# A change to a kernel

A Trainium2 kernel in raw Bass. Each change is traced through the code before it is run; then its result is given, and at the end why.

## The inputs

From the reference program:

~~~python
D_MODEL = 1024
BATCH = 1
SEQ = 512
DEPTH = 1
HEAD_DIM = 64
H_A = 8
H_B = 8
G_B = 2
R_B = H_B // G_B
H_TOT = H_A + H_B
D_A = H_A * HEAD_DIM
D_B = H_B * HEAD_DIM
D_MIX = D_A + D_B
D_KV_B = G_B * HEAD_DIM
DILATED = ((128, 1), (512, 4), (2048, 16))
CMP_LEN = 32
CMP_STRIDE = 16
CMP_HIDDEN = 256
SLC_BLOCK = 64
SLC_TOPK = 16
SLC_LOCAL = 2
WIN = 512
N_BUCKETS = 32
MAX_DIST = 2048
BLOCK_Q = 128
LN_EPS = 1e-5
NEG = -1e30
ALPHA = (2 * DEPTH) ** 0.25
BETA = (8 * DEPTH) ** -0.25
IN_SIZES = (D_A, D_A, D_A, D_A, D_B, 6 * D_KV_B, 3 * H_B, D_B)
IN_OFFSETS = tuple(int(v) for v in np.cumsum(IN_SIZES)[:-1])
D_IN = sum(IN_SIZES)
kernel_name = 'hymba_dilated_nsa_deepnorm_adaln'
_drawn_inputs = setup_inputs
def setup_inputs(seed: int = 0) -> dict:
    key = jax.random.key(seed)
    ks = jax.random.split(key, 12)
    f32 = jnp.float32
    col_scale = jnp.concatenate([
        jnp.ones(2 * D_A, f32), jnp.full((D_A,), BETA, f32), jnp.ones(D_A + D_B, f32),
        jnp.tile(jnp.repeat(jnp.array([1.0, BETA], f32), D_KV_B), 3),
        jnp.ones(3 * H_B + D_B, f32)])
    return {
        'x': jax.random.normal(ks[0], (BATCH, SEQ, D_MODEL), f32),
        'c': jax.random.normal(ks[1], (BATCH, D_MODEL), f32),
        'w_in': jax.random.normal(ks[2], (DEPTH, D_MODEL, D_IN), f32) * D_MODEL ** -0.5 * col_scale,
        'w_out': jax.random.normal(ks[3], (DEPTH, D_MIX, D_MODEL), f32) * D_MIX ** -0.5 * BETA,
        'cmp_pe': 0.02 * jax.random.normal(ks[4], (DEPTH, 2, CMP_LEN, HEAD_DIM), f32),
        'cmp_w1': jax.random.normal(ks[5], (DEPTH, 2, CMP_LEN * HEAD_DIM, CMP_HIDDEN), f32) * (CMP_LEN * HEAD_DIM) ** -0.5,
        'cmp_w2': jax.random.normal(ks[6], (DEPTH, 2, CMP_HIDDEN, HEAD_DIM), f32) * CMP_HIDDEN ** -0.5,
        'w_ada': jax.random.normal(ks[7], (DEPTH, D_MODEL, 3 * D_MODEL), f32) * 0.1 * D_MODEL ** -0.5,
        'b_ada': 0.01 * jax.random.normal(ks[8], (DEPTH, 3 * D_MODEL), f32),
        'ln_g': 1.0 + 0.01 * jax.random.normal(ks[9], (DEPTH, D_MODEL), f32),
        'ln_b': 0.01 * jax.random.normal(ks[10], (DEPTH, D_MODEL), f32),
        'rel_bias': 0.1 * jax.random.normal(ks[11], (N_BUCKETS, H_TOT), f32),
    }
def setup_inputs(seed=0):
    import zlib
    import numpy as np
    out = dict(_drawn_inputs(seed))
    spreads = {}
    factors = {'c': 2.878,
     'cmp_pe': 8.0,
     'cmp_w1': 4.375,
     'cmp_w2': 3.263,
     'w_ada': 2.789,
     'b_ada': 8.0,
     'ln_g': 5.688,
     'ln_b': 5.839,
     'rel_bias': 8.0}
    for name, (base, spread) in spreads.items():
        noise = np.random.default_rng([zlib.crc32(name.encode()), seed]).standard_normal(out[name].shape)
        drawn = base * np.exp(spread * noise) if base else spread * noise
        out[name] = __import__('jax').numpy.asarray(drawn.astype(out[name].dtype))
    for name, factor in factors.items():
        out[name] = (out[name] * factor).astype(out[name].dtype)
    return out
~~~

## The kernel

This version passes the check below. Parts that the changes do not touch are left out, as marked.

~~~python
from contextlib import ExitStack
import numpy as np
import concourse.bass as bass
from concourse import mybir
F32 = mybir.dt.float32
F32R = mybir.dt.float32r
ACT = mybir.ActivationFunctionType
ALU = mybir.AluOpType
AX = mybir.AxisListType
P = 128
SEQ = 512
D = 1024
NT = SEQ // P
KT = D // P
HD = 64
# ... lines 16 to 24 left out
QA, KA, VA, ZA, QB, KVB, GB, ZB = 0, 512, 1024, 1536, 2048, 2560, 3328, 3352
W1ST = GB + 24 - KVB
PAIRS = 8
CW = 384
# ... lines 29 to 38 stand in the diff
    return [("att", c, h, 0, i) for h in range(2) for i in range(NT)]
LAG_T = 3
LAG_V = 4
UNITS = [u for c in range(PAIRS) for u in units_of(c)]
NU = len(UNITS)
UBASE = [sum(len(units_of(b)) for b in range(c)) for c in range(PAIRS + 1)]
GROUP = []
# ... lines 46 to 49 left out
def group_last(m):
    return m + 1 == NU or GROUP[m + 1] != GROUP[m]
def evacs(n, on_act):
    return sum(evac_on_act(m) == on_act for m in range(n + 1))
def iters(s):
# ... lines 55 to 63 stand in the diff
    for s in range(1, 7):
# ... lines 65 to 69 left out
RAW = raw_order()
RAWI = {u: n for n, u in enumerate(RAW)}
# ... lines 72 to 90 left out
def build(nc, x, c_in, w_in, w_out, cmp_pe, cmp_w1, cmp_w2, w_ada, b_ada, ln_g, ln_b, rel_bias, consts, scratch, out):
    with ExitStack() as ctx:
        def sb(name, cols, dt=F32, parts=P):
            return ctx.enter_context(nc.sbuf_tensor(name, [parts, cols], dt))
        def sem(name):
            return ctx.enter_context(nc.semaphore(name))
        w_hi = sb("w_hi", KT * W1ST, F32R)
        w_lo = sb("w_lo", KT * W1ST, F32R)
        raw = sb("raw", NRAW * RAWC)
        with nc.sbuf_tensor("x_tok", [P, NT * D], F32) as x_tok_t:
# ... lines 101 to 108 left out
        vb = sb("vb", NT * 4 * 65)
        va = sb("va", 2 * NT * 2 * 65)
# ... lines 111 to 115 left out
        et = sb("et", 1024)
        tmp = sb("tmp", 512)
# ... lines 118 to 125 left out
        ident = sb("ident", P)
# ... lines 127 to 137 left out
        gates = small[:, 104:200]
# ... lines 139 to 146 left out
        hiv = h_hi[:, :].rearrange("p (k t) -> p k t", k=KT)
        lov = h_lo[:, :].rearrange("p (k t) -> p k t", k=KT)
        xT = os_[:, :].rearrange("p (k t) -> p k t", k=KT)
        bt = os_[:, 0:2 * 16 * 62].rearrange("p (v k n) -> p v k n", v=2, k=16)
        OS = os_[:, :].rearrange("p (t d) -> p t d", t=NT)
        Z = z[:, :].rearrange("p (t d) -> p t d", t=NT)
# ... lines 153 to 159 stand in the diff
        W2 = w2[:, :].rearrange("p (v j d) -> p v j d", v=2, j=2)
# ... lines 161 to 163 left out
        G = gates.rearrange("p (t b h) -> p t b h", t=NT, b=3)
# ... lines 165 to 175 left out
        def split_at(w, u):
            kind, a, b = u
# ... lines 178 to 190 left out
        def chunk(w, c, k, a, b):
            o = (c % 2) * KT * CW + k * CW
            return w[:, o + a:o + b]
        ps = ctx.enter_context(nc.psum_tensor("ps", [P, 4096], F32))
        def bank(b, a=0, n=512):
            return ps[:, 512 * b + a:512 * b + a + n]
# ... lines 197 to 203 stand in the diff
        t_in = [sem(f"t_in{b}") for b in range(2)]
# ... lines 205 to 219 left out
        lo_set = sem("lo_set")
# ... lines 221 to 226 stand in the diff
        bt_set = sem("bt_set")
# ... lines 228 to 233 left out
        pj = sem("pj")
        pj_act = sem("pj_act")
        pj_dve = sem("pj_dve")
        qk_done = sem("qk_done")
# ... lines 238 to 243 left out
        pv_done = sem("pv_done")
        og_set = sem("og_set")
        add_done = sem("add_done")
        gated = sem("gated")
# ... lines 248 to 267 left out
        def raw_free(eng, n):
            kind, a, b = RAW[n]
# ... lines 270 to 280 left out
        def evacuated(eng, n):
# ... lines 282 to 288 stand in the diff
        block = ctx.enter_context(nc.Block())
        @block.sync
        def _(sp):
            sp.dma_start(onehot, consts[:, 0:TROW]).then_inc(small_in, 16)
            sp.dma_start(rel[N_B:N_B + 2, :], consts[N_B:N_B + 2, TROW:TROW + 16]).then_inc(small_in, 16)
            sp.dma_start(rel[0:N_B, :], rel_bias).then_inc(small_in, 16)
            sp.dma_start(cT, c_in.rearrange("o (p k) -> (o p) k", k=KT)).then_inc(small_in, 16)
            sp.dma_start(ba_row, b_ada[:, 0:2 * D].rearrange("o (j q) -> (o j) q", q=P)).then_inc(small_in, 16)
            sp.dma_start(pe_row, cmp_pe.rearrange("v (k r) d -> (v k) (r d)", r=2)).then_inc(small_in, 16)
            def load_ada(g):
                if g >= 2:
                    sp.wait_ge(ada_acc, g - 1)
                for half in range(2):
                    k4 = slice(4 * half, 4 * half + 4)
                    for s in range(2):
                        src = w_ada[:, s * D + 256 * g:s * D + 256 * (g + 1)].rearrange("(p k) f -> p k f", k=KT)
                        sp.dma_start(ada[:, g % 2, s, k4, :], src[:, k4, :]).then_inc(ada_in[g % 2][half], 16)
            def load_raw(n):
                if n >= NRAW:
                    raw_free(sp, n - NRAW)
                kind, a, b = RAW[n]
                d, s = slot(n), raw_in[n % NRAW]
                if kind == "p1":
                    sp.dma_start(d.rearrange("p (k f) -> p k f", k=2),
                                 w_in[2 * a * P:2 * (a + 1) * P, KVB:KVB + W1ST]
# ... lines 314 to 320 stand in the diff
                elif kind == "w1":
                    k0, k1 = W1PARTS[b]
                    sp.dma_start(d[:, 0:(k1 - k0) * CMP_HID].rearrange("p (k f) -> p k f", f=CMP_HID),
                                 cmp_w1[a, k0 * P:k1 * P, :].rearrange("(k p) f -> p k f", p=P)).then_inc(s, 16)
                elif kind == "gate":
                    sp.dma_start(d[:, 0:D], w_ada[:, 2 * D:3 * D].rearrange("(p k) f -> p k f", k=KT)[:, a, :])\
                        .then_inc(s, 16)
                else:
                    sp.dma_start(d[:, 0:D], w_out[a * P:(a + 1) * P, :]).then_inc(s, 16)
            def load_tables(c):
                if c >= 2:
                    sp.wait_ge(lg_set, UBASE[c - 1])
# ... lines 333 to 341 stand in the diff
            load_raw(2)
            load_ada(3)
            load_raw(3)
            sp.dma_start(W2, cmp_w2.rearrange("v (j p) d -> p v j d", p=P)).then_inc(w2_in, 16)
            sp.wait_ge(trow_ev, 1)
            sp.dma_start(scratch, trow).then_inc(trow_out, 16)
            sp.wait_ge(trow_out, 16)
# ... lines 349 to 351 left out
            for s in range(PAIRS + 1):
                if 2 <= s < PAIRS:
                    load_tables(s)
                last = RAWI[{0: ("w1", 1, 2), 7: ("wo", 2, 0), 8: ("wo", 7, 0)}.get(s, ("ch", s + 1, 1))]
# ... lines 356 to 377 left out
        def _(pool):
# ... lines 379 to 412 left out
            def group_adds(n):
                kind, c, h, br, i = UNITS[n]
                if kind == "att" and c < 4:
                    r = GROUP[n]
                    pool.wait_ge(og_set, r + 1)
                    col = D // 2 + P * c + HD * h
                    if adds[0]:
                        pool.wait_ge(add_done, adds[0])
                    nc.gpsimd.tensor_tensor(OS[:, :, col:col + HD], OS[:, :, col:col + HD],
# ... lines 422 to 436 stand in the diff
            split_lo(("ch", 0, 0))
            split_lo(("ch", 0, 1))
            n = 0
            for s in range(PAIRS + 1):
                for j in range(iters(s)):
                    if s < 4 and j == iters(s) // 2:
# ... lines 443 to 446 left out
                    if s >= 1:
# ... lines 448 to 453 stand in the diff
                    group_adds(m)
            pool.wait_ge(ln_in, 48)
            for t in range(NT):
                pool.wait_ge(norm_set, t + 1)
                nc.gpsimd.tensor_tensor(yt[:, t % 2, :], yt[:, t % 2, :], lng, ALU.mult).then_inc(pool_step, 1)
                pool.wait_ge(pool_step, 5 + t)
                nc.gpsimd.tensor_tensor(yt[:, t % 2, :], yt[:, t % 2, :], lnb, ALU.add).then_inc(aff_set, 1)
        @block.scalar
        def _(act):
            def split_hi(u):
                src = raw_landed(act, u)
                kind, a, b = u
                if kind == "ch" and a == 0:
                    act.wait_ge(p1_used, 4)
                elif kind == "ch" and a == 1:
                    act.wait_ge(p1_used, KT)
                elif kind == "ch":
                    act.wait_ge(pj, 3 * (a - 1))
                elif kind == "wo":
                    act.wait_ge(pj, 21 if a < 3 else 24)
                n = width(u)
                nc.scalar.activation(split_at(w_hi, u), src[:, 0:n], ACT.Copy).then_inc(hi_set, 1)
            def q_or_k_hi(src, tile0, tile1, scale, s, n, backwards):
                for a, dst in ((0, tile0), (1, tile1)):
                    o = src[HD * a:HD * (a + 1), :]
                    if backwards:
                        o, dst = blocks(o)[:, :, ::-1], blocks(dst)
# ... lines 481 to 504 stand in the diff
                    .then_inc(kdup[c % 2], 16)
            def probs(n):
                kind, c, h, br, i = UNITS[n]
                act.wait_ge(lg_set, n + 1)
                if kind == "cmp":
                    v = lg[:, 512 * (n % 4):512 * (n % 4) + 256]
                    nc.scalar.activation(v, v, ACT.Exp, scale=-1.0).then_inc(ex_set, 1)
                else:
                    v = lg[:, 512 * (n % 4):512 * (n % 4) + P * (i + 1)]
                    nc.scalar.activation(v, v, ACT.Exp, bias=mn[:, n % 8:n % 8 + 1], scale=-1.0).then_inc(ex_set, 1)
            def evac(n):
                kind, c, h, br, i = UNITS[n]
# ... lines 517 to 526 left out
            for g in range(4):
                split_hi(("p1", g, 0))
                act.wait_ge(ss_set, g + 1)
                for k in (2 * g, 2 * g + 1):
                    act.wait_ge(xt_dve if k % 2 else xt_act, k // 2 + 1)
                    act.wait_ge(x_tr, KT)
                    nc.scalar.activation(hiv[:, k, :], xT[:, k, :], ACT.Identity, bias=ss[:, k:k + 1],
                                         scale=ss[:, 8 + k:9 + k]).then_inc(hhi_set, 1)
            split_hi(("ch", 0, 0))
            split_hi(("ch", 0, 1))
            act.wait_ge(p1_used, KT)
            act.wait_ge(consts_set, 8)
            for b in range(2):
                nc.scalar.activation(VB[:, 2 * b:2 * b + 2, :, :, 0:HD].rearrange("p t b g d -> p t (b g) d"),
                                     bank(b).rearrange("p (t c d) -> p t c d", t=2, c=4), ACT.Copy)\
# ... lines 542 to 548 stand in the diff
            def hidden_exp(v):
                act.wait_ge(w1_used, 3 * (v + 1))
                if v:
                    act.wait_ge(hs_set, 1)
# ... lines 553 to 559 stand in the diff
                        probs(n)
# ... lines 561 to 571 stand in the diff
                    if s == 0 and j == 2:
                        hidden_exp(0)
                    if s == 0 and j == 4:
# ... lines 575 to 577 left out
                        nc.scalar.activation(KC[0:HD, 0, :, 0:N_CMP], src, ACT.Copy)
# ... lines 579 to 587 stand in the diff
            for t in range(NT + 1):
                if t < NT:
# ... lines 590 to 592 left out
                    nc.scalar.activation(OTh[:, t % 2, :, :].rearrange("p k t -> p (k t)"), ps[:, 2048:3072],
                                         ACT.Copy, scale=0.5).then_inc(ot_hi, 1)
                if t >= 1:
# ... lines 596 to 598 left out
                    nc.scalar.activation(yt[:, (t - 1) % 2, :], yt[:, (t - 1) % 2, :], ACT.Identity,
                                         bias=nmr[:, t - 1:t], scale=rstd[:, t - 1:t]).then_inc(norm_set, 1)
        @block.vector
        def _(dve):
            steps = [0]
            def link(ins):
                steps[0] += 1
                ins.then_inc(dve_step, 1)
                dve.wait_ge(dve_step, steps[0])
# ... lines 608 to 614 left out
            def ada_sums(g):
                dve.wait_ge(ada_in[g % 2][0], 32 * (g // 2 + 1))
                if g == 0:
                    dve.wait_ge(small_in, 96)
                if g >= 1:
                    dve.wait_ge(ada_red, g)
                a = acc[:, :].rearrange("p (s f) -> p s f", s=2)
                for k in range(KT):
                    src = ada[:, g % 2, :, k, :]
                    if k == 4:
                        dve.wait_ge(ada_in[g % 2][1], 32 * (g // 2 + 1))
                    if k == 0:
                        ins = nc.vector.tensor_scalar(a, src, cT[:, 0:1], None, ALU.mult)
                    else:
                        ins = nc.vector.scalar_tensor_tensor(out=a, in0=src, scalar=cT[:, k:k + 1], in1=a,
                                                             op0=ALU.mult, op1=ALU.add)
                    if k < KT - 1:
                        link(ins)
                    else:
                        ins.then_inc(ada_acc, 1)
            def shift_scale(g):
# ... lines 636 to 638 left out
                nc.vector.tensor_tensor(sv, bank(7, 64 + 4 * g, 4).rearrange("p (s k) -> p s k", s=2),
                                        ba.rearrange("p (s k) -> p s k", s=2)[:, :, 2 * g:2 * g + 2],
                                        ALU.add).then_inc(ss_set, 1)
            def h_low(k):
                dve.wait_ge(hhi_set, k + 1)
                link(nc.vector.tensor_scalar(xT[:, k, :], xT[:, k, :], ss[:, 8 + k:9 + k], ss[:, k:k + 1],
# ... lines 645 to 654 stand in the diff
                h_low(2 * g)
                h_low(2 * g + 1)
                if g < 3:
                    ada_sums(g + 1)
            def blocks_of(v):
                for par in range(2):
                    for g in range(2):
# ... lines 662 to 665 left out
                        ins = nc.vector.tensor_tensor(bt[HD * par:HD * (par + 1), v, :, N_CMP * g:N_CMP * (g + 1)],
                                                      src, pe, ALU.add)
                ins.then_inc(bt_set, 1)
            def low(dst, src, hi, scale, backwards):
                if backwards:
                    dst, src, hi = blocks(dst), blocks(src)[:, :, ::-1], blocks(hi)
                return nc.vector.scalar_tensor_tensor(out=dst, in0=src, scalar=scale, in1=hi.bitcast(F32),
                                                      op0=ALU.mult, op1=ALU.subtract)
            dve.wait_ge(p1_used, KT)
            blocks_of(0)
            for br in range(2):
                dve.wait_ge(kb_hi, br + 1)
# ... lines 678 to 685 stand in the diff
                                    ALU.mult).then_inc(g_set, 1)
            dve.wait_ge(g_set, 1)
            def hidden(v):
                dve.wait_ge(he_set, v + 1)
                link(nc.vector.tensor_scalar(HE, HE, 1.0, None, ALU.add))
                link(nc.vector.reciprocal(HE, HE))
                for jj in range(2):
                    hb = bank(T_BANK + jj, 0, 62)
                    if v == 0:
                        ins = nc.vector.tensor_tensor(HS[:, jj, :], hb, HE[:, jj, :], ALU.mult)
                    else:
                        for r in range(2):
                            ins = nc.vector.tensor_tensor(HSV[:, jj, :, r, 0:N_CMP],
                                                          hb.rearrange("p (g n) -> p g n", g=2),
# ... lines 700 to 735 stand in the diff
                if n >= 4:
                    dve.wait_ge(tr_done, n - 3)
                if kind == "cmp":
# ... lines 739 to 770 left out
            def group_end(n):
# ... lines 772 to 783 left out
                if c < 4:
# ... lines 785 to 787 left out
                    dst = tmp[:, 256 * (adds[0] % 2):256 * (adds[0] % 2) + 256].rearrange("p (t d) -> p t d", t=NT)
                    adds[0] += 1
                    r = rc[:, 4:8]
                else:
                    dst = OS[:, :, P * (c - 4) + HD * h:P * (c - 4) + HD * (h + 1)]
                    r = rc[:, 0:4]
                nc.vector.tensor_tensor(dst, o[:, :, 0:HD], r.unsqueeze(2).to_broadcast([P, NT, HD]),
                                        ALU.mult).then_inc(og_set, 1)
            def gate_sums(u):
                src = raw_landed(dve, u)[:, 0:D]
                k = u[1]
                if k == 0:
                    ins = nc.vector.tensor_scalar(gacc[:, :], src, cT[:, 0:1], None, ALU.mult)
                else:
                    dve.wait_ge(gate_used, k)
                    ins = nc.vector.scalar_tensor_tensor(out=gacc[:, :], in0=src, scalar=cT[:, k:k + 1],
                                                         in1=gacc[:, :], op0=ALU.mult, op1=ALU.add)
# ... lines 805 to 811 stand in the diff
                        logits(n)
# ... lines 813 to 815 left out
                            evac(n - LAG_T)
# ... lines 817 to 825 stand in the diff
                    if s == 0 and j == 2:
                        hidden(0)
                    if s == 0 and j == 4:
                        dve.wait_ge(kc_hi, 1)
                        src = bank(7)[0:HD, 0:62].rearrange("p (g n) -> p g n", g=2)
                        for half in (0, HD):
                            ins = nc.vector.scalar_tensor_tensor(
# ... lines 833 to 835 left out
                    if s == 0 and j == 5:
                        hidden(1)
                        dve.wait_ge(cmp2, 2)
                        for g in range(2):
                            for r in range(2):
# ... lines 841 to 849 stand in the diff
            for m in range(NU - LAG_V - 1, NU):
# ... lines 851 to 854 left out
            nc.vector.scalar_tensor_tensor(out=et[:, :], in0=ps[:, 0:1024], scalar=1.0, in1=bgate, op0=ALU.add,
                                           op1=ALU.add).then_inc(g1_set, 1)
            dve.wait_ge(g1_set, 1)
            for t in range(NT + 1):
# ... lines 859 to 864 left out
                if t >= 1:
# ... lines 866 to 879 left out
                    nc.vector.tensor_scalar(mv[:, 1:2], mv[:, 1:2], LN_EPS, None, ALU.add).then_inc(var_set, 1)
# ... lines 881 to 887 left out
        def _(pe):
# ... lines 889 to 891 left out
            mm(ps[0:16, 2560:2560 + TROW - 512], rel, onehot[:, 512:TROW], start=True, stop=True).then_inc(pre_tr, 1)
# ... lines 893 to 900 stand in the diff
                for t in range(NT):
                    ins = nc.tensor.transpose(bank(k % 4, P * t, P), x_tok[:, t, P * k:P * (k + 1)], ident[:, :])
                ins.then_inc(x_tr, 1)
            def three(dst, ah, al, bh, bl, start, stop, shared=False):
                mm(dst, ah, bh, start=start, stop=False, skip_group_check=shared)
                mm(dst, ah, bl, start=False, stop=False, skip_group_check=shared)
# ... lines 907 to 912 stand in the diff
                    pe.wait_ge(ss_set, g)
# ... lines 914 to 923 left out
            for g in range(4):
                pe.wait_ge(hi_set, g + 1)
                pe.wait_ge(lo_set, g + 1)
                for k in (2 * g, 2 * g + 1):
                    pe.wait_ge(hhi_set, k + 1)
                    pe.wait_ge(hlo_set, k + 1)
                    last = k == KT - 1
                    for b, a in ((2, 0), (3, 128), (4, 256), (5, 512)):
                        three(bank(b), col(w_hi, k, a, a + P), col(w_lo, k, a, a + P), hiv[:, k, :], lov[:, k, :],
                              k == 0, last)
# ... lines 934 to 962 stand in the diff
                        ins = three(bank(t % 2), chunk(w_hi, c, k, P * e, P * e + P),
# ... lines 964 to 975 stand in the diff
                a, b = quantum(s, j)
# ... lines 977 to 994 left out
            def compress2(v):
                pe.wait_ge(hs_set, v + 1)
                if v == 0:
                    pe.wait_ge(w2_in, 16)
                    pe.wait_ge(ss_set, 4)
# ... lines 1000 to 1006 stand in the diff
# ... lines 1007 to 1009 left out
            def scores(n):
                kind, c, h, br, i = UNITS[n]
                if n < 2:
                    pe.wait_ge(bt_set, 2)
# ... lines 1014 to 1020 stand in the diff
                b = S_BANK + n % 2
                if kind == "cmp":
                    for i in range(NT):
                        for h in range(2):
                            qt = QS[:, c % 2, h, P * i:P * (i + 1)]
# ... lines 1026 to 1035 left out
            def turn(n):
                kind, c, h, br, i = UNITS[n]
# ... lines 1038 to 1054 left out
            def values(n):
                kind, c, h, br, i = UNITS[n]
                evacuated(pe, n)
                gi = GROUP[n]
                if n == 0 or GROUP[n - 1] != gi:
# ... lines 1060 to 1066 stand in the diff
                src = pt[:, 512 * (n % 2):512 * (n % 2) + 512]
                if kind == "cmp":
                    for i in range(NT):
                        ins = mm(bank(b, P * i, P), src[0:HD, P * i:P * (i + 1)], vc[:, P * (c // 2):P * (c // 2 + 1)],
# ... lines 1071 to 1080 stand in the diff
                    if s >= 1:
                        scores(n)
                    if s < PAIRS:
                        project(s, j)
                    if s == 0:
                        compress1(j // 3, j % 3)
                        if j == 3:
                            compress2(0)
# ... lines 1089 to 1095 stand in the diff
                            mm(bank(1), ones[:, :], gacc[:, 512:1024], start=True, stop=True).then_inc(grow, 1)
# ... lines 1097 to 1105 left out
            pe.wait_ge(gated, PAIRS)
# ... lines 1107 to 1174 left out
~~~

## The check

Each version is built for the chip and then run in the instruction-level simulator with its race detector on. The run must end, and the outputs must be finite and agree with the reference within bounds. A version can fail by a data race, a semaphore race, a deadlock, NaN or inf, wrong values, a read of memory that it has not written, or a refusal by the build. The simulator fills memory that was never written with NaN and refuses most reads of bytes that still belong to an earlier tile.

## Change 1, to the kernel above

~~~diff
--- before.py
+++ after.py
@@ -29,10 +29,18 @@
 RAWC = 2 * W1ST
 NRAW = 3
 TROW = 640
-def pieces(c):
-    if c < 4:
-        return (QB + P * c, ZA + P * c, ZB + P * c)
-    return (KA + P * (c - 4), QA + P * (c - 4), VA + P * (c - 4))
+CHUNKS = (
+    ((QB, ZA, ZB), (("q", 0, 0), ("z", 0, 0), ("z", 0, 1))),
+    ((QB + P, ZA + P, ZB + P), (("q", 1, 0), ("z", 1, 0), ("z", 1, 1))),
+    ((QB + 2 * P, ZA + 2 * P, ZB + 2 * P), (("q", 2, 0), ("z", 2, 0), ("z", 2, 1))),
+    ((QB + 3 * P, VA, VA + P), (("q", 3, 0), ("v", 0, 0), ("v", 0, 1))),
+    ((KA, QA, KA + P), (("k", 4, 0), ("q", 4, 0), ("k", 5, 0))),
+    ((QA + P, VA + 2 * P, VA + 3 * P), (("q", 5, 0), ("v", 1, 0), ("v", 1, 1))),
+    ((KA + 2 * P, QA + 2 * P, KA + 3 * P), (("k", 6, 0), ("q", 6, 0), ("k", 7, 0))),
+    ((QA + 3 * P, ZA + 3 * P, ZB + 3 * P), (("q", 7, 0), ("z", 3, 0), ("z", 3, 1))),
+)
+TILES = [t for _, ts in CHUNKS for t in ts]
+TILE = {t: n for n, t in enumerate(TILES)}
 def units_of(c):
     if c < 4:
         return [("cmp", c, 0, 0, 0)] + [("att", c, h, br, i) for h in range(2) for br in range(2) for i in range(NT)]
@@ -55,9 +63,17 @@
     return 6 if s == 0 else len(units_of(s - 1))
 def quantum(s, j):
     return 3 * j / iters(s), 3 * (j + 1) / iters(s)
-def tile_ends(s, j):
+def ended(s, j, lag):
+    j -= lag
+    while j < 0:
+        s -= 1
+        if s < 0:
+            return []
+        j += iters(s)
+    if s >= PAIRS:
+        return []
     a, b = quantum(s, j)
-    return [e for e in range(3) if a <= e + 1 - 1e-3 < b]
+    return [3 * s + e for e in range(3) if a <= e + 1 - 1e-3 < b]
 def raw_order():
     r = [("p1", g, 0) for g in range(4)] + [("ch", 0, 0), ("ch", 0, 1)]
     r += [("w1", 0, 0), ("w1", 0, 1), ("ch", 1, 0), ("w1", 0, 2), ("w1", 1, 0), ("ch", 1, 1), ("w1", 1, 1), ("w1", 1, 2)]
@@ -153,7 +169,7 @@
         K = kk[:, :].rearrange("p (s a l t) -> p s a l t", s=2, a=2, l=2)
         QS = qs[:, :].rearrange("p (s h t) -> p s h t", s=2, h=2)
         VB = vb[:, :].rearrange("p (t b g d) -> p t b g d", t=NT, b=2, g=2)
-        VAv = va[:, :].rearrange("p (s t h d) -> p s t h d", s=2, t=NT, h=2)
+        VAv = [w[:, :].rearrange("p (s t h d) -> p s t h d", s=2, t=NT, h=2) for w in (va, vb)]
         T = tb_[:, :].rearrange("p (s h x) -> p s h x", s=2, h=2)
         Tc = tc[:, :].rearrange("p (s i h n) -> p s i h n", s=2, i=NT, h=2)
         KC = kc[:, :].rearrange("p (l g n) -> p l g n", l=2, g=2)
@@ -197,7 +213,7 @@
         S_BANK, T_BANK, O_BANK = 2, 4, 6
         small_in = sem("small_in")
         w2_in = sem("w2_in")
-        x_in = sem("x_in")
+        x_in = [sem(f"x_in{half}") for half in range(2)]
         ada_in = [[sem(f"ada_in{b}{half}") for half in range(2)] for b in range(2)]
         raw_in = [sem(f"raw_in{b}") for b in range(NRAW)]
         trow_out = sem("trow_out")
@@ -221,6 +237,7 @@
         p1_used = sem("p1_used")
         tok_ev = sem("tok_ev")
         gb_exp = sem("gb_exp")
+        gb_tr = sem("gb_tr")
         g_set = sem("g_set")
         kb_hi = sem("kb_hi")
         kb_lo = sem("kb_lo")
@@ -282,7 +299,7 @@
             on_act = evac_on_act(n)
             eng.wait_ge(ev_act if on_act else ev_dve, evacs(n, on_act))
         def act_tiles(t):
-            return sum(not (m >= 12 and m % 3 == 2) for m in range(t + 1))
+            return sum(TILES[m][0] != "v" for m in range(t + 1))
         def store(sp, t):
             sp.wait_ge(aff_set, t + 1)
             sp.dma_start(out[0, t * P:(t + 1) * P, :], yt[:, t % 2, :]).then_inc(out_done[t % 2], 16)
@@ -314,7 +331,7 @@
                                  .rearrange("(k p) f -> p k f", p=P)).then_inc(s, 16)
                 elif kind == "ch":
                     dv = d[:, 0:4 * CW].rearrange("p (k f) -> p k f", k=4)
-                    for m, col in enumerate(pieces(a)):
+                    for m, col in enumerate(CHUNKS[a][0]):
                         sp.dma_start(dv[:, :, m * P:(m + 1) * P],
                                      w_in[4 * b * P:4 * (b + 1) * P, col:col + P]
                                      .rearrange("(k p) f -> p k f", p=P)).then_inc(s, 16)
@@ -333,9 +350,11 @@
                 h0 = H_A + 2 * c if c < 4 else 2 * (c - 4)
                 src = bass.AP(scratch.tensor, h0 * TROW, [[1, P], [TROW, 2], [1, SEQ]])
                 sp.dma_start(T[:, c % 2, :, :], src).then_inc(t_in[c % 2], 16)
+            for half in range(2):
+                f = slice(512 * half, 512 * half + 512)
+                sp.dma_start(x_tok[:, :, f], x[0].rearrange("(t p) d -> p t d", p=P)[:, :, f]).then_inc(x_in[half], 16)
             load_ada(0)
             load_raw(0)
-            sp.dma_start(x_tok, x[0].rearrange("(t p) d -> p t d", p=P)).then_inc(x_in, 16)
             load_ada(1)
             load_raw(1)
             load_ada(2)
@@ -422,15 +441,16 @@
                                             tmp[:, 256 * (adds[0] % 2):256 * (adds[0] % 2) + 256]
                                             .rearrange("p (t d) -> p t d", t=NT), ALU.add).then_inc(add_done, 1)
                     adds[0] += 1
-                if n + 1 == UBASE[c + 1]:
-                    col = D // 2 + P * c if c < 4 else P * (c - 4)
+                if n + 1 == UBASE[c + 1] and c != 3:
+                    pool.wait_ge(og_set, GROUP[n] + 1)
                     if c < 4:
                         pool.wait_ge(add_done, adds[0])
-                    else:
-                        pool.wait_ge(og_set, GROUP[n] + 1)
-                    pool.wait_ge(pj_dve, 3 * (c % 4) + 3)
-                    nc.gpsimd.tensor_tensor(OS[:, :, col:col + P], OS[:, :, col:col + P], Z[:, :, col:col + P],
-                                            ALU.mult).then_inc(gated, 1)
+                    gate_pair(c)
+            def gate_pair(c):
+                col = D // 2 + P * c if c < 4 else P * (c - 4)
+                pool.wait_ge(pj_dve, TILE["z", c % 4, 1] + 1)
+                nc.gpsimd.tensor_tensor(OS[:, :, col:col + P], OS[:, :, col:col + P], Z[:, :, col:col + P],
+                                        ALU.mult).then_inc(gated, 1)
             adds = [0]
             for g in range(4):
                 split_lo(("p1", g, 0))
@@ -448,6 +468,9 @@
                         m = n - LAG_V - 1
                         if m >= 0 and group_last(m):
                             group_adds(m)
+                        if s == PAIRS and j == 2:
+                            pool.wait_ge(add_done, adds[0])
+                            gate_pair(3)
                         n += 1
             for m in range(NU - LAG_V - 1, NU):
                 if group_last(m):
@@ -481,24 +504,26 @@
                     ins = nc.scalar.activation(dst, o, ACT.Copy, scale=scale)
                 ins.then_inc(s, n)
             def tile_part(t):
-                c, e = t // 3, t % 3
+                kind, c, part = TILES[t]
                 src = bank(t % 2)
-                if c < 4 and e > 0:
-                    act.wait_ge(pj, t + 1)
+                if kind == "v":
+                    return
+                act.wait_ge(pj, t + 1)
+                if kind == "z":
                     if c >= 1:
-                        act.wait_ge(pj_dve, t - 2)
-                    nc.scalar.activation(et[:, 512 * (e - 1):512 * e], src, ACT.Tanh, scale=0.5).then_inc(pj_act, 1)
-                elif (c < 4) or e == 1:
-                    act.wait_ge(pj, t + 1)
+                        act.wait_ge(pj_dve, TILE["z", c - 1, part] + 1)
+                    nc.scalar.activation(et[:, 512 * part:512 * part + 512], src, ACT.Tanh, scale=0.5)\
+                        .then_inc(pj_act, 1)
+                elif kind == "q":
                     if c >= 2:
                         act.wait_ge(qk_done, UBASE[c - 1])
                     q_or_k_hi(src, QS[0:HD, c % 2, 0, :], QS[HD:P, c % 2, 1, :], -HD ** -0.5, pj_act, 1, True)
-                elif e == 0:
-                    act.wait_ge(pj, t + 1)
-                    act.wait_ge(qk_done, UBASE[2] if c == 4 else UBASE[4] if c == 5 else UBASE[c - 1])
+                else:
+                    act.wait_ge(qk_done, UBASE[{4: 2, 5: 4, 6: 5, 7: 6}[c]])
                     q_or_k_hi(src, K[0:HD, c % 2, 0, 0, :], K[HD:P, c % 2, 1, 0, :], 1.0, pj_act, 1, False)
-            def double_keys(c):
-                act.wait_ge(pj_dve, 3 * c + 1)
+            def double_keys(t):
+                kind, c, part = TILES[t]
+                act.wait_ge(pj_dve, t + 1)
                 act.dma_start(K[HD:P, c % 2, 0, :, :].bitcast(F32), K[0:HD, c % 2, 0, :, :].bitcast(F32))\
                     .then_inc(kdup[c % 2], 16)
                 act.dma_start(K[0:HD, c % 2, 1, :, :].bitcast(F32), K[HD:P, c % 2, 1, :, :].bitcast(F32))\
@@ -542,7 +567,7 @@
                     .then_inc(tok_ev, 1)
             for br in range(2):
                 q_or_k_hi(bank(4 + br), K[0:HD, 0, br, 0, :], K[HD:P, 1, br, 0, :], 1.0, kb_hi, 1, False)
-            nc.scalar.activation(gates, bank(6, 0, 96), ACT.Exp, scale=-1.0).then_inc(gb_exp, 1)
+            nc.scalar.activation(tmp[96:120, :], bank(6)[96:120, :], ACT.Exp, scale=-1.0).then_inc(gb_exp, 1)
             act.wait_ge(kb_lo, 2)
             act.dma_start(K[HD:P, 0, :, :, :].bitcast(F32), K[0:HD, 0, :, :, :].bitcast(F32)).then_inc(kdup[0], 16)
             act.dma_start(K[0:HD, 1, :, :, :].bitcast(F32), K[HD:P, 1, :, :, :].bitcast(F32)).then_inc(kdup[1], 16)
@@ -553,7 +578,6 @@
                 nc.scalar.activation(HE, ps[:, 2048:3072].rearrange("p (j n) -> p j n", j=2)[:, :, 0:62], ACT.Exp,
                                      scale=-1.0).then_inc(he_set, 1)
             n = 0
-            pending = []
             for s in range(PAIRS + 1):
                 for j in range(iters(s)):
                     if s >= 1:
@@ -561,11 +585,11 @@
                         if n >= LAG_T and evac_on_act(n - LAG_T):
                             evac(n - LAG_T)
                         n += 1
-                    for t in pending:
+                    for t in ended(s, j, 2):
+                        if TILES[t][0] == "k":
+                            double_keys(t)
+                    for t in ended(s, j, 1):
                         tile_part(t)
-                    if s >= 4 and s < PAIRS and j >= 2 and tile_ends(s, j - 2) == [0]:
-                        double_keys(s)
-                    pending = [3 * s + e for e in tile_ends(s, j)] if s < PAIRS else []
                     for u in at_iter(s, j):
                         if u[0] != "gate":
                             split_hi(u)
@@ -579,9 +603,6 @@
                         nc.scalar.activation(KC[HD:P, 0, :, 0:N_CMP], src, ACT.Copy).then_inc(kc_hi, 1)
                     if s == 0 and j == 5:
                         hidden_exp(1)
-                for t in pending:
-                    tile_part(t)
-                pending = []
             for m in range(NU - LAG_T, NU):
                 if evac_on_act(m):
                     evac(m)
@@ -645,10 +666,10 @@
                                              ALU.mult, ALU.add))
                 nc.vector.tensor_tensor(lov[:, k, :], xT[:, k, :], hiv[:, k, :].bitcast(F32),
                                         ALU.subtract).then_inc(hlo_set, 1)
-            ada_sums(0)
             for k in range(1, KT, 2):
                 dve.wait_ge(x_tr, k + 1)
                 nc.vector.tensor_copy(xT[:, k, :], bank(k % 4)).then_inc(xt_dve, 1)
+            ada_sums(0)
             for g in range(4):
                 shift_scale(g)
                 dve.wait_ge(ss_set, g + 1)
@@ -678,8 +699,8 @@
                 low(K[0:HD, 0, br, 1, :], bank(4 + br)[0:HD, :], K[0:HD, 0, br, 0, :], 1.0, False)
                 low(K[HD:P, 1, br, 1, :], bank(4 + br)[HD:P, :], K[HD:P, 1, br, 0, :], 1.0, False).then_inc(kb_lo, 1)
             blocks_of(1)
-            dve.wait_ge(gb_exp, 1)
-            link(nc.vector.tensor_scalar(gates, gates, 1.0, None, ALU.add))
+            dve.wait_ge(gb_tr, 1)
+            link(nc.vector.tensor_scalar(gates, bank(6, 0, 96), 1.0, None, ALU.add))
             link(nc.vector.reciprocal(gates, gates))
             dve.wait_ge(consts_set, 8)
             nc.vector.tensor_tensor(G0, G[:, :, 0, :], cmask.unsqueeze(2).to_broadcast([P, NT, 8]),
@@ -700,36 +721,33 @@
                                                           HE[:, jj, :].rearrange("p (g n) -> p g n", g=2), ALU.mult)
                 ins.then_inc(hs_set, 1)
             def tile_part(t):
-                c, e = t // 3, t % 3
+                kind, c, part = TILES[t]
                 src = bank(t % 2)
-                if c < 4 and e > 0:
-                    ev = et[:, 512 * (e - 1):512 * e]
+                if kind != "v":
                     dve.wait_ge(pj_act, act_tiles(t))
+                if kind == "z":
+                    ev = et[:, 512 * part:512 * part + 512]
                     for m in range(2):
-                        dst = Z[:, 2 * (e - 1):2 * e, m * 512 + P * c:m * 512 + P * (c + 1)]
+                        dst = Z[:, 2 * part:2 * part + 2, m * 512 + P * c:m * 512 + P * (c + 1)]
                         v = src.rearrange("p (t m d) -> p t m d", t=2, m=2)[:, :, m, :]
                         w = ev.rearrange("p (t m d) -> p t m d", t=2, m=2)[:, :, m, :]
                         ins = nc.vector.scalar_tensor_tensor(out=dst, in0=w, scalar=1.0, in1=v, op0=ALU.add,
                                                              op1=ALU.mult)
-                    ins.then_inc(pj_dve, 1)
-                elif c < 4 or e == 1:
-                    dve.wait_ge(pj_act, act_tiles(t))
-                    if c >= 2:
-                        dve.wait_ge(qk_done, UBASE[c - 1])
+                elif kind == "q":
                     low(QS[HD:P, c % 2, 0, :], src[0:HD, :], QS[0:HD, c % 2, 0, :], -HD ** -0.5, True)
-                    low(QS[0:HD, c % 2, 1, :], src[HD:P, :], QS[HD:P, c % 2, 1, :], -HD ** -0.5, True)\
-                        .then_inc(pj_dve, 1)
-                elif e == 0:
-                    dve.wait_ge(pj_act, act_tiles(t))
+                    ins = low(QS[0:HD, c % 2, 1, :], src[HD:P, :], QS[HD:P, c % 2, 1, :], -HD ** -0.5, True)
+                elif kind == "k":
                     low(K[0:HD, c % 2, 0, 1, :], src[0:HD, :], K[0:HD, c % 2, 0, 0, :], 1.0, False)
-                    low(K[HD:P, c % 2, 1, 1, :], src[HD:P, :], K[HD:P, c % 2, 1, 0, :], 1.0, False)\
-                        .then_inc(pj_dve, 1)
+                    ins = low(K[HD:P, c % 2, 1, 1, :], src[HD:P, :], K[HD:P, c % 2, 1, 0, :], 1.0, False)
                 else:
                     dve.wait_ge(pj, t + 1)
-                    if c >= 6:
-                        dve.wait_ge(pv_done, UBASE[c - 1])
-                    nc.vector.tensor_copy(VAv[:, c % 2, :, :, 0:HD],
-                                          src.rearrange("p (t h d) -> p t h d", t=NT, h=2)).then_inc(pj_dve, 1)
+                    if c == 1:
+                        dve.wait_ge(pv_done, UBASE[4])
+                    for pp in range(2):
+                        ins = nc.vector.tensor_copy(
+                            VAv[c][:, pp, 2 * part:2 * part + 2, :, 0:HD],
+                            src.rearrange("p (t q h d) -> p t q h d", t=2, q=2, h=2)[:, :, pp, :, :])
+                ins.then_inc(pj_dve, 1)
             def logits(n):
                 kind, c, h, br, i = UNITS[n]
                 dve.wait_ge(qk_done, n + 1)
@@ -805,7 +823,6 @@
                 ins.then_inc(gate_used, 1)
             adds = [0]
             n = 0
-            pending = []
             for s in range(PAIRS + 1):
                 for j in range(iters(s)):
                     if s >= 1:
@@ -817,9 +834,8 @@
                         if n > LAG_V and group_last(n - LAG_V - 1):
                             group_end(n - LAG_V - 1)
                         n += 1
-                    for t in pending:
+                    for t in ended(s, j, 1):
                         tile_part(t)
-                    pending = [3 * s + e for e in tile_ends(s, j)] if s < PAIRS else []
                     for u in at_iter(s, j):
                         if u[0] == "gate":
                             gate_sums(u)
@@ -841,9 +857,6 @@
                                 ins = nc.vector.tensor_copy(vc[32 * r:32 * r + 32, P * g + HD * r:P * g + HD * r + HD],
                                                             bank(6)[32 * r:32 * r + 32, HD * g:HD * g + HD])
                         ins.then_inc(cmp_set, 1)
-                for t in pending:
-                    tile_part(t)
-                pending = []
             for m in range(NU - LAG_T, NU):
                 if not evac_on_act(m):
                     evac(m)
@@ -893,8 +906,9 @@
             pe.wait_ge(consts_set, 1)
             nc.tensor.transpose(bank(7, 0, 16), ba_row, ident[0:16, 0:16])
             nc.tensor.transpose(bank(7, 16, 32), pe_row, ident[0:32, 0:32]).then_inc(pre_tr, 1)
-            pe.wait_ge(x_in, 16)
             for k in range(KT):
+                if k % 4 == 0:
+                    pe.wait_ge(x_in[k // 4], 16)
                 if k >= 4:
                     m = k - 4
                     pe.wait_ge(xt_dve if m % 2 else xt_act, m // 2 + 1)
@@ -907,6 +921,9 @@
                 return mm(dst, al, bh, start=False, stop=stop, skip_group_check=shared)
             def col(w, k, a, b):
                 return w[:, k * W1ST + a:k * W1ST + b]
+            def v_cols(w, k):
+                a = w[:, k * W1ST + 3 * P:k * W1ST + 4 * P]
+                return bass.AP(a.tensor, a.offset, [list(a.ap[0]), [2 * P, 2], [1, P]])
             def ada_total(g):
                 pe.wait_ge(ada_acc, g + 1)
                 if g >= 1:
@@ -934,29 +951,33 @@
                     if k % 2 and g < 3:
                         ada_total(g + 1)
                     for t in range(NT):
-                        ht, lt = hiv[:, k, P * t:P * (t + 1)], lov[:, k, P * t:P * (t + 1)]
-                        for q, a in ((0, 384), (1, 640)):
-                            three(bank(t // 2, 256 * (t % 2) + P * q, P), ht, lt, col(w_hi, k, a, a + P),
-                                  col(w_lo, k, a, a + P), k == 0 and t % 2 == 0 and q == 0, last, True)
-                        ins = three(bank(6, 24 * t, 24), ht, lt, col(w_hi, k, 768, 792), col(w_lo, k, 768, 792),
-                                    k == 0 and t == 0, last, True)
-                    ins.then_inc(p1_used, 1)
+                        three(bank(t // 2, 256 * (t % 2), 256), hiv[:, k, P * t:P * (t + 1)],
+                              lov[:, k, P * t:P * (t + 1)], v_cols(w_hi, k), v_cols(w_lo, k),
+                              k == 0 and t % 2 == 0, last, True)
+                    three(bank(6)[0:120, :], col(w_hi, k, W1ST - 120, W1ST), col(w_lo, k, W1ST - 120, W1ST),
+                          hiv[:, k, :], lov[:, k, :], k == 0, last).then_inc(p1_used, 1)
+            def gates_by_token():
+                pe.wait_ge(gb_exp, 1)
+                for t in range(NT):
+                    ins = nc.tensor.transpose(bank(6, 24 * t, 24), tmp[96:120, P * t:P * (t + 1)],
+                                              ident[96:120, 96:120])
+                ins.then_inc(gb_tr, 1)
             def tile_range(t, lo, hi):
                 c, e = t // 3, t % 3
-                by_token = c < 4 and e > 0 or c >= 4 and e == 2
-                groups = [(k,) for k in range(KT)] if not by_token else \
-                    [(tt, k) for tt in (range(2 * (e - 1), 2 * e) if c < 4 else range(NT)) for k in range(KT)]
+                by_token = TILES[t][0] in "zv"
+                part = TILES[t][2]
+                groups = [(tt, k) for tt in range(2 * part, 2 * part + 2) for k in range(KT)] if by_token else \
+                    [(0, k) for k in range(KT)]
                 n = len(groups)
-                for m, gr in enumerate(groups):
+                for m, (tt, k) in enumerate(groups):
                     if not lo <= m / n < hi:
                         continue
-                    k = gr[-1]
                     if m == 0:
                         if t < 2:
                             pe.wait_ge(tok_ev, t + 1)
                         else:
                             pe.wait_ge(pj_dve, t - 1)
-                    if e == 0 and k % 4 == 0 and not by_token:
+                    if e == 0 and k % 4 == 0:
                         pe.wait_ge(hi_set, 4 + 2 * c + k // 4 + 1)
                         pe.wait_ge(lo_set, 4 + 2 * c + k // 4 + 1)
                     if not by_token:
@@ -964,12 +985,9 @@
                                     chunk(w_lo, c, k, P * e, P * e + P), hiv[:, k, :], lov[:, k, :],
                                     k == 0, k == KT - 1)
                     else:
-                        tt = gr[0]
-                        a, b = (P, 3 * P) if c < 4 else (2 * P, 3 * P)
-                        w = b - a
-                        o = (tt % 2 if c < 4 else tt) * w
-                        ins = three(bank(t % 2, o, w), hiv[:, k, P * tt:P * (tt + 1)], lov[:, k, P * tt:P * (tt + 1)],
-                                    chunk(w_hi, c, k, a, b), chunk(w_lo, c, k, a, b), k == 0, k == KT - 1)
+                        ins = three(bank(t % 2, 256 * (tt % 2), 256), hiv[:, k, P * tt:P * (tt + 1)],
+                                    lov[:, k, P * tt:P * (tt + 1)], chunk(w_hi, c, k, P, 3 * P),
+                                    chunk(w_lo, c, k, P, 3 * P), k == 0, k == KT - 1)
                     if m == n - 1:
                         ins.then_inc(pj, 1)
             def project(s, j):
@@ -1000,7 +1018,7 @@
                     for jj in range(2):
                         ins = mm(bank(7)[0:HD, 0:62], W2[:, 0, jj, :], HS[:, jj, :], start=jj == 0, stop=jj == 1)
                 else:
-                    pe.wait_ge(gb_exp, 1)
+                    pe.wait_ge(g_set, 1)
                     for g in range(2):
                         for jj in range(2):
                             ins = mm(bank(6)[0:HD, HD * g:HD * (g + 1)],
@@ -1014,7 +1032,7 @@
                 else:
                     pe.wait_ge(lg_set, n - 1)
                 if n == UBASE[c]:
-                    pe.wait_ge(pj_dve, 3 * c + (1 if c < 4 else 2))
+                    pe.wait_ge(pj_dve, TILE["q", c, 0] + 1)
                     if c < 4:
                         pe.wait_ge(cmp_set, 1)
                     pe.wait_ge(kdup[c // 2 if c < 4 else c % 2], 16 if c < 4 else 16 + 32 * (c // 2 - 1))
@@ -1060,7 +1078,7 @@
                     pe.wait_ge(cmp_set, 2)
                     pe.wait_ge(tok_ev, 2)
                     if c >= 4:
-                        pe.wait_ge(pj_dve, 3 * c + 3)
+                        pe.wait_ge(pj_dve, TILE["v", c // 2 - 2, 1] + 1)
                     if gi >= 2:
                         pe.wait_ge(og_set, gi - 1)
                 b = O_BANK + gi % 2
@@ -1071,10 +1089,11 @@
                                  start=True, stop=True)
                 else:
                     for m in range(i + 1):
-                        v = VB[:, m, br, c // 2, :] if c < 4 else VAv[:, c % 2, m, h, :]
+                        v = VB[:, m, br, c // 2, :] if c < 4 else VAv[c // 2 - 2][:, c % 2, m, h, :]
                         ins = mm(bank(b, 65 * i, 65), src[:, P * m:P * (m + 1)], v, start=m == 0, stop=m == i)
                 ins.then_inc(pv_done, 1)
             pe.wait_ge(flip_set, 1)
+            gates_by_token()
             n = 0
             for s in range(PAIRS + 1):
                 for j in range(iters(s)):
@@ -1089,7 +1108,7 @@
                         if j == 5:
                             compress2(1)
                     else:
-                        if s == PAIRS and j == 0:
+                        if s == PAIRS and j == 2:
                             pe.wait_ge(gate_used, KT)
                             pe.wait_ge(pj_dve, 24)
                             mm(bank(0), ones[:, :], gacc[:, 0:512], start=True, stop=True)
~~~

### Trace

1. Hunks in diff order.
- `CHUNKS`, `TILES`, `TILE` replace `pieces`.
- `ended(s, j, lag)` replaces `tile_ends` and `pending`.
- `VAv` becomes two views, over `va` and `vb`.
- `x_in` becomes two semaphores, and `gb_tr` is added.
- `act_tiles` counts non-"v" tiles; the chunk loads use `CHUNKS`; x is loaded first, in halves.
- Pool gets `gate_pair`, with pair 3 deferred to s = 8, j = 2.
- ACT and DVE `tile_part` dispatch on kind; `double_keys` takes a tile.
- Gate logits are projected transposed into bank 6 rows 96:120, exponentiated into `tmp[96:120]`, and transposed back on PE.
- `ada_sums(0)` moves behind the xT copies.
- `v_cols` merges two V matmuls.
- PE waits are re-indexed, and the `gacc` matmuls move to j = 2.

2. x load. Two DMAs carry `.then_inc(x_in[half], 16)`. PE waits for `x_in[0]` at k = 0 and `x_in[1]` at k = 4. Transposes k = 0..3 read columns 0..511, which are half 0. Each semaphore has one DMA, so 16 means landed, as the Trainium skill's DMA page requires.

3. Can the moved `ada_sums(0)` block? DVE first waits `x_tr` 2, 4, 6, 8. PE at k >= 4 waits `xt_dve`/`xt_act`, supplied by those copies and ACT's. SP issues x before `load_ada(2)`, whose `ada_acc` wait needs DVE. No printed line of this chain needs `ada_acc`, so there is no cycle.

4. V projection. W1ST = 3328 + 24 - 2560 = 792. `v_cols` steps 256 twice from column 384: columns 384..511 and 640..767, the two old slices. The output is 256 columns at `256 * (t % 2)`, as before. Start is set only for k = 0 and even t. Odd t finds its bits cleared and overwrites, which the Trainium skill's PSUM page allows for disjoint columns. Partition step stays in dim 0.

5. Gates. The stationary columns are 672..791, so gate columns 768..791 land on rows 96..119. `bank(6)[0:120, :]` is one whole bank. ACT has waited `p1_used` KT before `tmp[96:120, :] <- Exp(bank(6)[96:120])`. `gates_by_token` waits `gb_exp`, then transposes [24, 128] with `ident[96:120, 96:120]` into columns 24t..24t+23. Both inputs start at partition 96, a legal row group, and types are fp32. The result has token partitions and 24 columns per t, the old layout. exp then +1 and reciprocal are unchanged.

6. Does PE reuse bank 6 or tmp too soon? DVE reads `bank(6, 0, 96)` after `gb_tr`, and `g_set` comes later on its chain. `compress2(1)` now waits `g_set` before it writes bank 6. `values(0)` waits `cmp_set` 2. The first `group_end` write to `tmp` follows `gb_tr`. Could DVE's wait deadlock against `pe.wait_ge(flip_set, 1)`? The setter of `flip_set` is not printed; no printed DVE line behind `gb_tr` sets it, so nothing closes a cycle.

7. Scheduling counts. iters = 6, then 17 four times, then 8 four times; UBASE = 0, 17, 34, 51, 68, 76, 84, 92, 100. Stage s projects chunk s and scores pair s-1. `ended(8, 0, 1)` maps to s = 7, j = 7: 2.625 <= 2.999 < 3, giving tile 23. First stage: tile 2 ends at (0, 5), evacuated at (1, 0) after `logits(0)`. That needs `scores(0)`, which needs only `pj_dve` 1. Project t = 3 needs `pj_dve` 2, from tile 1 at (0, 4). No cycle.

8. Middle, stage 4: k4 is t = 12, q4 is 13, k5 is 14. k5 goes to K slot 1, occupied by pairs 2 and 3, and waits `qk_done` 68. It ends at (4, 16), and ACT takes it at (5, 0); PE issues `scores(67)` at (4, 16). Satisfied. `double_keys(14)` at (5, 1) waits `pj_dve` 15, from DVE at (5, 0). k6 waits 76 and k7 waits 84, pair 4 and pair 5 being the previous users. `kdup[1]` reaches 16 + 32 + 32 = 80, the value pair 7 asks; `kdup[0]` reaches 80 for pair 6.

9. The removed DVE `qk_done` wait for q: is QS low now unprotected? ACT waits `qk_done >= UBASE[c - 1]` before its hi write and `pj_act`; DVE waits `pj_act >= act_tiles(t)`. ACT skips v and DVE's count skips v, so the counts agree (20 in total). The order is carried transitively.

10. V reuse of `vb`. Both tensors have 1040 columns of 65-wide groups, so the ones column 64 coincides. v(1, 0) is t = 16, ending (5, 5), evacuated (5, 6), after `pv_done` 68: every VB reader has finished. PE runs the values of unit 67 a few iterations into stage 5, before it needs that evacuation. Readers wait TILE["v", 1, 1] + 1 = 18; for pairs 4 and 5 it is 12. Source `(t q h d)` matches columns VA..VA+255, with q as the pair.

11. Bank rotation. Tile t waits `pj_dve` t-1, so tile t-2 has left bank t % 2. Weight waits at e = 0 cover the later tiles, because every e = 0 tile is q or k and passes all eight k. Chunk a's overwrite wait `3 * (a - 1)` still means chunk a-2 is done.

12. z and gating. `et` half `part` waits for TILE["z", c-1, part] + 1, its prior reader. z3 is t = 22, 23; the uses of `et` in omitted lines cannot be judged. `gate_pair(c)` needs 3c + 3 for c < 3 and 24 for z3. Pair 3 is gated once at (8, 2), after all `add_done`, and pair 7 in the tail; `gated` reaches 8. PE's `gacc` matmuls at (8, 2) wait `pj_dve` 24, which DVE reaches at (8, 0), so banks 0 and 1 are free.

13. Space is unchanged and two semaphores are added. The riskiest new access is the overwrite of `vb` by v(1, ·), closed by `dve.wait_ge(pv_done, UBASE[4])`; next is bank 6, closed by `gb_tr` and `g_set`. No fault was found, so a pass is forecast, with residual doubt over omitted uses of `et` and `tmp` and the build's treatment of the 3-D moving operand.

Verdict before the run: it passes the check (chance of passing: 84 in 100).

### Result

The version passed the check.

## Why change 1 passed

A near version deadlocked:

~~~text
DeadlockException: Deadlock detected!
simulate(): machine quiescent with 15 timeline(s) still parked — deadlock:
  Core 0: DVE waits for PE, PE waits for DVE.
  Core 0: DVE is stuck at I-1943 (EventSemaphore, just before kernel.py:787): tr_done (Sem152) is 89 and must be >= 90. PE I-4565 (Matmult, kernel.py:1071) would add 1, but comes 4 instructions after I-4560, where PE is stuck; 10 more instructions would add to it.
  Core 0: PE is stuck at I-4560 (Matmult, kernel.py:1114): pj_dve (Sem147) is 23 and must be >= 24. DVE I-1951 (TensorScalarPtr, kernel.py:734) would add 1, but comes 5 instructions after I-1943, where DVE is stuck.
[cut]
~~~

From that version to this one:

~~~diff
--- before.py
+++ after.py
@@ -1109,5 +1109,5 @@
                             compress2(1)
                     else:
-                        if s == PAIRS and j == 0:
+                        if s == PAIRS and j == 2:
                             pe.wait_ge(gate_used, KT)
                             pe.wait_ge(pj_dve, 24)
~~~

The fragile place is the end of stage 7. `ended(s, j, 1)` now hands tile 23, the second part of the last z tile, to DVE at s = 8, j = 0, where `tile_part` follows that iteration's `evac(n - LAG_T)`. With n = 92 the lagged unit is 89, whose evacuation needs `tr_done` 90. PE supplies that with its turn of unit 89, placed in its queue after any `gacc` matmuls of the same iteration.

The near version put those matmuls at `j == 0`. Its message shows the circle: PE stands at `pj_dve` 23, needing 24. DVE stands at `tr_done` 89, needing 90. PE's increment comes 4 instructions after its stuck point, DVE's 5 after its own. The DVE wait is likely the one inside `evac(89)`, whose body is left out.

`if s == PAIRS and j == 2:` breaks the circle. PE has by then queued the turns of units 89 and 90, so DVE can finish j = 0, including tile 23, and `pj_dve` reaches 24 before PE needs it. The rule comes from the code and the message: an engine stuck at a wait cannot issue the later instruction that the other engine needs. Whether `j == 1` would also do is not run.

On a chip. No chip run of this version is shown, and a pass in the simulator leaves that open.

The trace in hindsight. Step 12 decided it: "`gacc` matmuls at (8, 2) wait `pj_dve` 24, which DVE reaches at (8, 0)" is true. It did not ask what DVE needs from PE before that point, which is unit 89's turn, so the near deadlock went untested. Step 13 ranked the `vb` overwrite and bank 6 as riskiest instead.

Step 7 is false in "`scores(0)`, which needs only `pj_dve` 1": the code also waits `bt_set` 2, `cmp_set` 1 and `kdup` 16.

Steps 6 and 12 rested on left-out lines, for the setter of `flip_set` and the other uses of `et`. The pass settles both for the simulator, along with step 13's doubt over the strided moving operand at the build.

To carry over. When a producer's last increment moves from the end of one stage into the next stage's first iteration, check every early wait on it: list what the producer must first get from the waiting engine, and whether that stands behind the wait in the queue.
